# A change to a kernel

A Trainium2 kernel in Tile for eight cores. Each change is traced through the code before it is run; then its result is given, and at the end why.

## The inputs

From the reference program:

~~~python
D_MODEL = 1024
BATCH = 1
SEQ = 1024
DEPTH = 1
CHUNK = 64
RNN_WIDTH = 1024
RNN_HEADS = 8
RNN_HEAD_DIM = RNN_WIDTH // RNN_HEADS
CONV_WIDTH = 4
LRU_C = 8.0
SGU_WIDTH = 1024
SGU_GROUPS = 8
SGU_GROUP_DIM = SGU_WIDTH // SGU_GROUPS
SGU_BLOCK = 2 * CHUNK
D_FF = 3 * D_MODEL
FFN_CONV_WIDTH = 3
N_BRANCHES = 2
N_MOD = 6
EPS = 1e-6
IN_COLS = 2 * RNN_WIDTH + 2 * SGU_WIDTH + N_BRANCHES * D_MODEL
kernel_name = "hybrid_rglru_sgu_convffn_block"
_drawn_inputs = setup_float32
def setup_float32(seed: int = 0) -> dict:
    key = jax.random.key(0)
    ks = jax.random.split(key, 26)
    def nrm(k, shape, scale):
        return jax.random.normal(k, shape, jnp.float32) * scale
    a_c = jax.random.uniform(ks[12], (DEPTH, RNN_WIDTH), jnp.float32, 0.9, 0.999)
    s = a_c ** (1.0 / LRU_C)
    lru_lambda = jnp.log(s) - jnp.log1p(-s)
    return {
        "x": nrm(ks[0], (BATCH, SEQ, D_MODEL), 1.0),
        "c": nrm(ks[1], (BATCH, D_MODEL), 1.0),
        "w_ada": nrm(ks[2], (DEPTH, D_MODEL, N_MOD * D_MODEL), D_MODEL ** -0.5),
        "b_ada": nrm(ks[3], (DEPTH, N_MOD * D_MODEL), 0.02),
        "norm_mix_g": 1.0 + nrm(ks[4], (DEPTH, D_MODEL), 0.05),
        "w_in": nrm(ks[5], (DEPTH, D_MODEL, IN_COLS), D_MODEL ** -0.5),
        "rnn_conv_w": nrm(ks[6], (DEPTH, CONV_WIDTH, RNN_WIDTH), CONV_WIDTH ** -0.5),
        "rnn_conv_b": nrm(ks[7], (DEPTH, RNN_WIDTH), 0.02),
        "lru_w_a": nrm(ks[8], (DEPTH, RNN_HEADS, RNN_HEAD_DIM, RNN_HEAD_DIM), RNN_HEAD_DIM ** -0.5),
        "lru_b_a": nrm(ks[9], (DEPTH, RNN_WIDTH), 0.02),
        "lru_w_x": nrm(ks[10], (DEPTH, RNN_HEADS, RNN_HEAD_DIM, RNN_HEAD_DIM), RNN_HEAD_DIM ** -0.5),
        "lru_b_x": nrm(ks[11], (DEPTH, RNN_WIDTH), 0.02),
        "lru_lambda": lru_lambda,
        "sgu_ln_g": 1.0 + nrm(ks[13], (DEPTH, SGU_WIDTH), 0.05),
        "sgu_ln_b": nrm(ks[14], (DEPTH, SGU_WIDTH), 0.02),
        "sgu_w_s": nrm(ks[15], (DEPTH, SGU_GROUPS, SGU_BLOCK, SGU_BLOCK), SGU_BLOCK ** -0.5),
        "sgu_b_s": 1.0 + nrm(ks[16], (DEPTH, SGU_GROUPS, SGU_BLOCK), 0.1),
        "w_branch_a": nrm(ks[17], (DEPTH, RNN_WIDTH, D_MODEL), RNN_WIDTH ** -0.5),
        "w_branch_b": nrm(ks[18], (DEPTH, SGU_WIDTH, D_MODEL), SGU_WIDTH ** -0.5),
        "w_out": nrm(ks[19], (DEPTH, D_MODEL, D_MODEL), D_MODEL ** -0.5),
        "norm_ffn_g": 1.0 + nrm(ks[20], (DEPTH, D_MODEL), 0.05),
        "w_up": nrm(ks[21], (DEPTH, D_MODEL, 2 * D_FF), D_MODEL ** -0.5),
        "ffn_conv_w": nrm(ks[22], (DEPTH, FFN_CONV_WIDTH, 2 * D_FF), FFN_CONV_WIDTH ** -0.5),
        "ffn_conv_b": nrm(ks[23], (DEPTH, 2 * D_FF), 0.02),
        "w_down": nrm(ks[24], (DEPTH, D_FF, D_MODEL), D_FF ** -0.5),
        "norm_final_g": 1.0 + nrm(ks[25], (D_MODEL,), 0.05),
    }
def setup_float32(seed=0):
    import zlib
    import numpy as np
    out = dict(_drawn_inputs(seed))
    spreads = {}
    factors = {'lru_b_a': 38.301,
     'lru_b_x': 8.0,
     'sgu_ln_g': 6.996,
     'sgu_ln_b': 28.588,
     'ffn_conv_b': 6.072,
     'rnn_conv_b': 3.577,
     'sgu_b_s': 3.564,
     'norm_ffn_g': 2.725}
    for name, (base, spread) in spreads.items():
        noise = np.random.default_rng([zlib.crc32(name.encode()), seed]).standard_normal(out[name].shape)
        drawn = base * np.exp(spread * noise) if base else spread * noise
        out[name] = __import__('jax').numpy.asarray(drawn.astype(out[name].dtype))
    for name, factor in factors.items():
        out[name] = (out[name] * factor).astype(out[name].dtype)
    return out
def setup_inputs():
    return {k: jnp.asarray(v).astype(jnp.bfloat16) for k, v in setup_float32(0).items()}
~~~

## The kernel

This version passes the check below. Parts that the changes do not touch are left out, as marked.

~~~python
from concourse import mybir, bass, masks
from concourse.libnrt import PhysicalAddress, get_dma_mask_from_physical, logical_to_physical_core_id
BF = mybir.dt.bfloat16
F32 = mybir.dt.float32
AF = mybir.ActivationFunctionType
OP = mybir.AluOpType
SH = ("core_a", "core_b", "hbm")
EPS = 1e-6
def input_shard_spec():
    return {
        "rnn_conv_w": (None, None, SH),
        "rnn_conv_b": (None, SH),
        "lru_w_a": (None, SH, None, None),
        "lru_b_a": (None, SH),
        "lru_w_x": (None, SH, None, None),
        "lru_b_x": (None, SH),
        "lru_lambda": (None, SH),
        "sgu_ln_g": (None, SH),
        "sgu_ln_b": (None, SH),
        "sgu_w_s": (None, SH, None, None),
        "sgu_b_s": (None, SH, None),
    }
def kernel(tc, ins, outs):
    nc = tc.nc
    V, S, G, T = nc.vector, nc.scalar, nc.gpsimd, nc.tensor
    out = outs[0]
    def bc(ap, shape):
        return ap.to_broadcast(shape)
    def dep(later, earlier, reason):
        tc.add_manual_dep(
            later.ins, earlier.ins.name,
            mybir.DependencyInfo(mybir.DependencyClass.Sync, mybir.DependencyReason.DATA), reason=reason)
    with tc.sbuf_pool(name="sb", bufs=1) as pool, tc.psum_pool(name="ps", bufs=1) as pp, \
            tc.manual_schedule():
        def tl(shape, dt=BF, name=None, tag=None, bufs=None):
            kw = {}
            if tag is not None:
                kw["tag"] = tag
            if bufs is not None:
                kw["bufs"] = bufs
            return pool.tile(shape, dt, name=name, **kw)
        cnt = [0]
        def ps(tag="mm", shape=(128, 512), bufs=None, dt=F32):
            bufs = {"mm": 5, "bb": 2, "sm": 1}[tag]
            cnt[0] += 1
            return pp.tile(list(shape), dt, name=f"p{cnt[0]}_{tag}", tag=tag, bufs=bufs)
        e0r = tl([128, 8, 2], F32, "e0r")
        e1r = tl([128, 8, 4], F32, "e1r")
        str_ = [tl([128, 8, 24], F32, f"str{w}") for w in range(2)]
        yar = [tl([128, 8, 64], BF, f"yar{w}") for w in range(2)]
        ubr = [tl([128, 8, 64], BF, f"ubr{w}") for w in range(2)]
        tgr = [tl([128, 8, 2, 64], BF, f"tgr{w}") for w in range(2)]
        H2 = [tl([128, 8, 8, 64], BF, f"H2{w}") for w in range(2)]
        acr = [[tl([128, 8, 64], BF, f"acr{w}{j}") for j in range(3)] for w in range(2)]
        shared = [e0r, e1r, *str_, *yar, *ubr, *tgr, *H2, *acr[0], *acr[1]]
        with tc.collective(replica_groups=[list(range(8))], shared_outs=[s[:] for s in shared], sems=27) as cc:
            si = [0]
            groups = {}
            def xch(dst, src, a2a, grp=None, n=1):
                st = groups.setdefault(grp, [None, 0, []]) if grp else [None, 0, []]
                if st[0] is None:
                    st[0] = cc.sems[si[0]]
                    si[0] += 1
                if a2a:
                    pat = dict(rearrange="R p S f -> S p R f")
                else:
                    pat = dict(repeat="R p f -> S p R f")
                st[1] += cc.remote_dma_broadcast_einops(dst, src, remote_sem=st[0], **pat)
                st[2].append(dst)
                if len(st[2]) == n:
                    cc.wait_inc(st[0], st[1], acquire=st[2])
                return cc.last_trigger
            inflight = []
            def load(dst, src, nbytes, lim=1100000):
                d_ = nc.sync.dma_start(out=dst, in_=src)
                tot = nbytes
                for e, nb in reversed(inflight):
                    tot += nb
                    if tot > lim:
                        dep(d_, e, "bounded load depth")
                        break
                inflight.append((d_, nbytes))
                return d_
            X = ins["x"][0]
            wada = ins["w_ada"][0].rearrange("(k p) c -> p k c", p=128)
# ... lines 86 to 102 left out
            S.dma_start(out=rowsL[8:9, :], in_=ins["lru_lambda"][:, :])
            pid = nc.sync.partition_id()
            for w in range(2):
                load(xo[w * 64:(w + 1) * 64, :], xo_src[w, bass.ds(pid * 64, 64), :], 131072)
            ada1 = tl([128, 8, 256], BF, "ada1", tag="ada", bufs=2)
            for hh in range(2):
                load(ada1[:, 4 * hh:4 * hh + 4, :], wada[:, 4 * hh:4 * hh + 4, bass.ds(pid * 256, 256)], 262144,
                     lim=2000000)
            nc.sync.dma_start(out=rowsE[0:8, :], in_=ins["norm_mix_g"][0].rearrange("(a p) -> a p", p=128))
            nc.sync.dma_start(out=rowsE[8:10, :], in_=bada[bass.ds(pid * 2, 2), :])
            w_sec = {}
            winT = tl([128, 6144], BF, "winT", tag="win")
            def load_sec(nm, base, width):
                o = {"xr": 0, "zv": 1024, "gr": 2048, "zu": 3072, "g": 4096}[nm]
                w_sec[nm] = winT[:, o:o + 8 * width].rearrange("p (k c) -> p k c", k=8)
                return [load(w_sec[nm][:, 4 * h:4 * h + 4, :], win[:, 4 * h:4 * h + 4, bass.ds(pid * width + base, width)],
                             256000) for h in range(2)]
            load_sec("xr", 0, 128)
            first_w = load_sec("zv", 3072, 128)[0]
            nc.sync.dma_start(out=lwa[:], in_=ins["lru_w_a"][0, 0])
            nc.sync.dma_start(out=lwx[:], in_=ins["lru_w_x"][0, 0])
            nc.sync.dma_start(out=ws[:], in_=ins["sgu_w_s"][0, 0])
            gr_w = load_sec("gr", 1024, 128)[1]
            load_sec("g", 4096, 256)
            second_w = load_sec("zu", 2048, 128)[0]
            nc.sync.dma_start(out=rowsC[0:8, :], in_=ins["norm_ffn_g"][0].rearrange("(a p) -> a p", p=128))
            nc.sync.dma_start(out=rowsC[8:16, :], in_=ins["norm_final_g"][:].rearrange("(a p) -> a p", p=128))
            nc.sync.dma_start(out=rowsC[16:20, :], in_=bada[bass.ds(pid * 4 + 16, 4), :])
            nc.sync.dma_start(out=fcr[0:3], in_=fcw[:, :, bass.ds(pid * 384, 384)])
            nc.sync.dma_start(out=fcr[3:4], in_=fcb[:, :, bass.ds(pid * 384, 384)])
            def load_big(src, nm, tag):
                wt = tl([128, 8, 1024], BF, nm, tag=tag)
                s = src.rearrange("(k p) c -> p k c", p=128)
                for i in range(8):
                    load(wt[:, i, :], s[:, i, :], 262144)
                return wt
            wB = load_big(ins["w_branch_b"][0], "wB", "wb")
            wA = load_big(ins["w_branch_a"][0], "wA", "wa")
# ... lines 141 to 149 left out
            wu = tl([128, 8, 2, 384], BF, "wu")
            for kk in range(4):
                for s_ in range(2):
                    load(wu[:, 2 * kk:2 * kk + 2, s_, :], wup[:, 2 * kk:2 * kk + 2, s_, bass.ds(pid * 384, 384)],
                         200000)
            ones = tl([128, 512], BF, "ones")
            V.memset(ones[:], 1.0)
            identf = tl([128, 128], F32, "identf")
            masks.make_identity(nc, identf[:])
# ... lines 159 to 163 left out
            V.memset(mhalf[:], -0.5)
            epst = tl([128, 1], F32, "epst")
            V.memset(epst[:], EPS)
            dmy = tl([128, 2], F32, "dmy")
            V.memset(dmy[:], 0.5)
            for i, nm in enumerate(["rnn_conv_b", "lru_b_a", "lru_b_x"]):
                G.dma_start(out=rowsA[4 + i:5 + i, :], in_=ins[nm][:, :])
            G.dma_start(out=rowsA[0:4, :], in_=ins["rnn_conv_w"][0])
            def warm(n):
                p = ps("mm")
                for _ in range(n):
                    T.matmul(p[:], ones[:, 0:128], ones[:], start=True, stop=True)
            S.activation(dmy[:, 1:2], dmy[:, 0:1], AF.Gelu_apprx_tanh)
            warm(4)
            pL = ps("sm", bufs=2, dt=BF, shape=(128, 32))
            T.transpose(pL[:, 0:9], rowsL[:], ident[0:9, 0:9])
            colL = tl([128, 9], F32, "colL")
# ... lines 181 to 190 left out
            def own_rstd(w):
                b = slice(64 * w, 64 * w + 64)
                V.scalar_tensor_tensor(sqj[b, 0:512], xo[b, 0:512], 1.0 / 1024, xo[b, 0:512], OP.mult, OP.mult,
                                       accum_out=ssq[b, 0:1])
                S.activation(sqj[b, 512:1024], xo[b, 512:1024], AF.Square, scale=1.0 / 32, accum_out=ssq[b, 1:2])
                V.scalar_tensor_tensor(ssq[b, 0:1], ssq[b, 0:1], EPS, ssq[b, 1:2], OP.add, OP.add)
                G.tensor_tensor(ssq[b, 0:1], ssq[b, 0:1], mhalf[b, 0:1], OP.pow)
            def own_dg(w):
                b = slice(64 * w, 64 * w + 64)
                V.tensor_scalar(dg[b, :], ident[b, 64 * w:64 * w + 64], ssq[b, 0:1], None, OP.mult)
            own_rstd(0)
            own_dg(0)
            def ada_mm(wt, psum, n, col0):
                for q in range(n):
                    for k in range(8):
                        T.matmul(psum[:, col0 + q:col0 + q + 1], wt[:, k, q * 128:(q + 1) * 128], cact[:, k:k + 1],
                                 start=(k == 0), stop=(k == 7))
            e0s = tl([128, 2], F32, "e0s")
            xn = [tl([128, 8, 64], BF, f"xn{w}", tag="xn", bufs=2) for w in range(2)]
            def own_t(w):
                pn = [ps(t, shape=(128, 128 * n)) for t, n in (("bb", 1), ("mm", 1), ("mm", 2))]
                for k in range(8):
                    i = min(k // 2, 2)
                    T.matmul(pn[i][:, (k - 2 * i) * 64:(k - 2 * i + 1) * 64],
                             xo[64 * w:64 * w + 64, k * 128:(k + 1) * 128],
                             dg[64 * w:64 * w + 64, :], start=True, stop=True)
                return pn
            def own_ev(w, pn):
                r = [p_[:].rearrange("p (a b) -> p a b", b=64) for p_ in pn]
                S.activation(xn[w][:, 0:2, :], r[0], AF.Copy)
                if w == 1:
                    S.activation(xn[w][:, 2:4, :], r[1], AF.Copy)
                else:
                    V.tensor_copy(xn[w][:, 2:4, :], r[1])
                return S.activation(xn[w][:, 4:8, :], r[2], AF.Copy)
            def own_send(w, parts, after=None):
                for i_, (k0, k1) in enumerate(parts):
                    t_ = xch(H2[w][:, :, k0:k1, :].rearrange("p r k t -> p r (k t)"),
                             xn[w][:, k0:k1, :].rearrange("p k t -> p (k t)"), False,
                             *(("n1", 2) if w else ()))
                    if i_ == 0 and after is not None:
                        dep(t_, after, "loads first")
            own_ev(0, own_t(0))
            own_send(0, ((0, 2),))
            pm1 = ps("sm", bufs=2, shape=(128, 8))
            pA = ps("mm", dt=BF, shape=(128, 32))
# ... lines 237 to 243 left out
            pX = ps("bb", dt=BF, shape=(128, 1024), bufs=2)
# ... lines 245 to 260 left out
            hTs = {}
            def modulate(w, k, eng):
                h_ = tl([128, 512], BF, f"hT{w}{k}", tag=f"hT{k}", bufs=2)
                src = H2[w][:, :, k, :]
                dst = h_[:].rearrange("p (r t) -> p r t", t=64)
                if eng is S:
                    S.activation(dst, src, AF.Identity, bias=B1[:, k:k + 1], scale=A1[:, k:k + 1])
                else:
                    eng.tensor_scalar(dst, src, A1[:, k:k + 1], B1[:, k:k + 1], OP.mult, OP.add)
                hTs.setdefault(w, {})[k] = h_
            def sec_mm(w, nm, c0=0):
                p = ps("mm")
                for k in range(8):
                    T.matmul(p[:], w_sec[nm][:, k, c0:c0 + 128], hTs[w][k][:], start=(k == 0), stop=(k == 7))
                return p
# ... lines 276 to 278 left out
            def rnn_halo():
                V.tensor_scalar(hh[:], hx[:], cw[0], None, OP.mult)
                V.scalar_tensor_tensor(hh[:, 0:2], hx[:, 1:3], cw[1], hh[:, 0:2], OP.mult, OP.add)
                V.scalar_tensor_tensor(hh[:, 0:1], hx[:, 2:3], cw[2], hh[:, 0:1], OP.mult, OP.add)
            def rnn_mm(w):
                p = sec_mm(w, "xr")
                c1 = tl([128, 512], BF, f"c1{w}", tag="c1")
                S.activation(c1[:], p[:], AF.Identity, bias=cb, scale=cw[3])
                st8[w]["px"], st8[w]["c1"] = p, c1
            def rnn_cv(w):
                p, c1 = st8[w]["px"], st8[w]["c1"]
                xc = tl([128, 512], BF, f"xc{w}", tag="xc")
                if w == 1:
                    V.tensor_tensor(c1[:, 0:3], c1[:, 0:3], hh[:], OP.add)
                V.scalar_tensor_tensor(c1[:, 1:512], p[:, 0:511], cw[2], c1[:, 1:512], OP.mult, OP.add)
                V.scalar_tensor_tensor(c1[:, 2:512], p[:, 0:510], cw[1], c1[:, 2:512], OP.mult, OP.add)
                V.scalar_tensor_tensor(xc[:, 3:512], p[:, 0:509], cw[0], c1[:, 3:512], OP.mult, OP.add)
                V.tensor_copy(xc[:, 0:3], c1[:, 0:3])
                if w == 0:
                    V.tensor_copy(hx[:], p[:, 509:512])
                st8[w]["xc"] = xc
            def zv_mm(w):
                p = ps("mm")
                hT = hTs[w]
                for kh in range(2):
                    for t in range(4):
                        for k in range(4 * kh, 4 * kh + 4):
                            T.matmul(p[:, t * 128:(t + 1) * 128], hT[k][:, t * 128:(t + 1) * 128],
                                     w_sec["zv"][:, k, :], start=(t == 0 and k == 0), stop=(k == 7),
                                     skip_group_check=True)
                v = tl([128, 4, 128], BF, f"v{w}", tag="v", bufs=2)
                S.activation(v[:].rearrange("p a b -> p (a b)"), p[:], AF.Gelu_apprx_tanh)
                st8[w]["v"] = v
            def zv_stats(w):
                v = st8[w]["v"]
                st = tl([128, 24], F32, f"st{w}", tag="st", bufs=2)
                for t in range(4):
                    V.bn_stats(st[:, t * 6:(t + 1) * 6], v[:, t, :])
                xch(str_[w][:], st[:], False)
# ... lines 318 to 320 left out
                pr = ps("mm")
                T.matmul(pr[:], lwa[:], xc[:], start=True, stop=True)
                pi = ps("mm")
# ... lines 324 to 332 left out
            def rnn_exp(w):
                tr = st8[w]["tr"]
                S.activation(tr[:], tr[:], AF.Exp, bias=sp4[:], scale=sp4[:])
            def rnn_act(w):
                d = st8[w]
                tr, t_ = d["tr"], d["t_"]
                S.activation(t_[:], t_[:], AF.Sqrt, scale=0.25)
            def rnn_c1(w):
                d = st8[w]
                V.scalar_tensor_tensor(d["t_"][:], d["tr"][:], 1.0, d["t_"][:], OP.add, OP.mult)
                V.tensor_tensor(d["t_"][:], d["t_"][:], d["ti"][:], OP.mult)
            def rnn_c2(w):
                d = st8[w]
                h = tl([128, 512], F32, f"h{w}", tag="h")
                init = 0.0 if w == 0 else hcar[:]
                V.tensor_tensor_scan(h[:], d["tr"][:], d["t_"][:], init, OP.mult, OP.add)
                d["h"] = h
            def rnn_c3(w):
                d = st8[w]
                h = d["h"]
                yg = tl([128, 8, 64], BF, f"yg{w}", tag="yg", bufs=1)
                (G, V)[w].tensor_tensor(yg[:].rearrange("p a b -> p (a b)"), h[:], d["gr"][:], OP.mult)
                xch(yar[w][:], yg[:], True, f"b{w}", 3 - w)
                if w == 0:
                    V.tensor_copy(hcar[:], h[:, 511:512])
            def sec(w, nm, c0=0, key=None):
                st8[w]["p" + (key or nm)] = sec_mm(w, nm, c0)
            def gelu_of(w, nm):
                g = tl([128, 512], BF, f"{nm}_{w}", tag=f"gl{nm}", bufs=2)
                S.activation(g[:], st8[w]["p" + nm][:], AF.Gelu_apprx_tanh)
                st8[w][nm] = g
            def gate_mm(w, b):
                sec(w, "g", b * 128, f"g{b}")
            def gate_act(w, b):
                if b == 0:
                    st8[w]["tg"] = tl([128, 8, 2, 64], BF, f"tg{w}", tag="tg", bufs=1)
                tg = st8[w]["tg"]
                p = st8[w][f"pg{b}"]
                S.activation(tg[:, :, b, :], p[:].rearrange("p (s f) -> p s f", f=64), AF.Tanh, scale=0.5)
                if b == 1:
                    xch(tgr[w][:].rearrange("p s b f -> p s (b f)"), tg[:].rearrange("p s b f -> p s (b f)"), True,
                        f"b{w}", 3 - w)
            def sgu_norm1(w):
                mv = tl([128, 4, 2], F32, f"mv{w}", tag="mv")
                rs = tl([128, 4], F32, f"rs{w}", tag="rs")
                for t in range(4):
                    V.bn_aggr(mv[:, t, :], str_[w][:, :, t * 6:(t + 1) * 6])
                V.tensor_scalar(rs[:], mv[:, :, 1], EPS, None, OP.add)
                G.tensor_tensor(rs[:], rs[:], mhalf[:], OP.pow)
                st8[w]["mv"], st8[w]["rs"] = mv, rs
            def sgu_norm2(w):
                v, mv, rs = st8[w]["v"], st8[w]["mv"], st8[w]["rs"]
                for t in range(4):
                    G.tensor_scalar(v[:, t, :], v[:, t, :], mv[:, t, 0:1], rs[:, t:t + 1], OP.subtract, OP.mult)
            def mix_mm(w):
                v = st8[w]["v"]
                p = ps("mm")
                for t in range(4):
                    T.matmul(p[:, t * 128:(t + 1) * 128], v[:, t, :], wsT[:], start=True, stop=True)
                st8[w]["pmix"] = p
            def mix_ev(w):
                p = st8[w]["pmix"]
                sg = tl([128, 512], BF, f"sg{w}", tag="sg")
                V.scalar_tensor_tensor(sg[:].rearrange("p (a b) -> p a b", b=128),
                                       p[:].rearrange("p (a b) -> p a b", b=128), lng,
                                       bc(Cb[:, None, :], [128, 4, 128]), OP.mult, OP.add)
                ub = tl([128, 8, 64], BF, f"ub{w}", tag="ub", bufs=1)
                V.tensor_tensor(ub[:].rearrange("p a b -> p (a b)"), sg[:], st8[w]["zu"][:], OP.mult)
                xch(ubr[w][:], ub[:], True, *((f"b{w}", 3) if w == 0 else ()))
            for k, e_ in enumerate((V, V, V, G, V, V, V, V)):
                modulate(0, k, e_)
            own_dg(1)
            for i, nm in enumerate(["sgu_ln_g", "sgu_ln_b"]):
                G.dma_start(out=rowsB[i:1 + i, :], in_=ins[nm][:, :])
            G.dma_start(out=bsr[:], in_=ins["sgu_b_s"][0])
# ... lines 408 to 411 left out
            V.tensor_scalar(sp4[:], sp[:], -4.0, None, OP.mult)
            pP = ps("sm", dt=BF, shape=(128, 16))
            T.transpose(pP[:, 0:7], rowsA[:], ident[0:7, 0:7])
            colA = tl([128, 10], F32, "colA")
# ... lines 416 to 433 left out
            rnn_exp(0)
            pW = ps("sm", dt=BF, shape=(128, 136))
            T.transpose(pW[:, 0:128], ws[:], ident[:])
            T.transpose(pW[:, 128:130], rowsB[:], ident[0:2, 0:2])
# ... lines 438 to 440 left out
            gate_mm(0, 0)
            pC = ps("sm", bufs=2, shape=(128, 256))
            T.matmul(pC[:, 0:128], ones[:, 0:128], wsT[:], start=True, stop=True)
            T.matmul(pC[:, 128:256], ones[0:1, 0:128], bsr[:], start=True, stop=True)
            Cb = tl([128, 128], F32, "Cb")
            V.tensor_copy(Cb[:], pC[:, 128:256])
            V.scalar_tensor_tensor(Cb[:], pC[:, 0:128], lnb, Cb[:], OP.mult, OP.add)
            for k, e_ in enumerate((G, G, G, G, V, V, V, V)):
                modulate(1, k, e_)
            gate_act(0, 0)
# ... lines 451 to 453 left out
            sgu_norm2(0)
            rnn_act(0)
            rnn_c1(0)
            sec(0, "zu")
            pD = ps("sm", bufs=2, dt=BF, shape=(128, 64))
            T.transpose(pD[:, 0:20], rowsC[:], ident[0:20, 0:20])
            for i in range(6):
                T.transpose(pD[:, 20 + 4 * i:24 + 4 * i], fcr[:, i // 3, (i % 3) * 128:(i % 3 + 1) * 128],
                            ident[0:4, 0:4])
            colC = tl([128, 44], F32, "colC")
            V.tensor_copy(colC[:], pD[:, 0:44])
            gelu_of(0, "zu")
            rnn_mm(1)
            mix_mm(0)
            rnn_c2(0)
            rnn_c3(0)
            mix_ev(0)
            rnn_cv(1)
            zv_mm(1)
            zv_stats(1)
            sec(1, "gr")
            gelu_of(1, "gr")
            rnn_b(1)
            rnn_exp(1)
            rnn_act(1)
            sec(1, "zu")
            gelu_of(1, "zu")
            x2 = [tl([128, 8, 64], F32, f"x2{w}") for w in range(2)]
            r64 = lambda a: a.rearrange("p (a b) -> p a b", b=64)
            f3 = lambda a: a.rearrange("p a b c -> p (a b) c")
            def ws_half(p, wt, rhs, h, ms=range(4)):
                for m in ms:
                    for k in range(8):
                        T.matmul(p[:, m * 64:(m + 1) * 64], wt[:, k, (4 * h + m) * 128:(4 * h + m + 1) * 128],
                                 rhs[:, k, :], start=(k == 0), stop=(k == 7))
            mp = {}
            hs = (slice(0, 4), slice(4, 8))
            def branch_mm(w, b, halves=(0, 1), ms=range(4)):
                for h in halves:
                    if ms[0] == 0:
                        p = ps(("bb", "mm")[h], shape=(128, 256))
                        mp[(w, b, h)] = r64(p[:])
                        mp[(w, b, h, "p")] = p
                    ws_half(mp[(w, b, h, "p")], (wA, wB)[b], (yar, ubr)[b][w], h, ms)
            mpart = {}
            def m_mul(w, b, i, last=False):
                if i == 0:
                    mpart[(w, b)] = tl([128, 8, 64], F32, f"m{b}{w}", tag="F", bufs=3)
                    if last:
                        mp[w] = tl([128, 8, 64], BF, f"mm{w}", tag="m", bufs=2)
                tg = f3(tgr[w][:, 4 * b:4 * b + 4])
                V.scalar_tensor_tensor(mpart[(w, b)][:, hs[i], :], tg[:, hs[i], :], 1.0, mp[(w, b, i)], OP.add, OP.mult)
            def m_add(w, b, i):
                V.tensor_tensor(mp[w][:, hs[i], :], mpart[(w, b)][:, hs[i], :], mpart[(w, 1 - b)][:, hs[i], :], OP.add)
            def merge(w, b, last):
                for i in range(2):
                    m_mul(w, b, i, last)
                    if last:
                        m_add(w, b, i)
            def outproj(w):
                po = [ps(t, shape=(128, 256)) for t in ("bb", "mm")]
                for ph in ((0, 0), (0, 1), (1, 0), (1, 1)):
                    kh, mh = ph
                    for m in range(4):
                        for k in range(4 * kh, 4 * kh + 4):
                            T.matmul(po[mh][:, m * 64:(m + 1) * 64],
                                     wO[:, k, (4 * mh + m) * 128:(4 * mh + m + 1) * 128], mp[w][:, k, :],
                                     start=(m == 0 and k == 0), stop=(k == 7), skip_group_check=True)
                mp[(w, "o")] = po
            def addres(dst, po, gate, res, sq, nm):
                for i, h in enumerate(hs):
                    t1 = tl([128, 4, 64], F32, f"{nm}{i}", tag="H", bufs=2)
                    V.tensor_tensor(t1[:], r64(po[i][:]), bc(gate[:, h, None], [128, 4, 64]), OP.mult)
                    V.tensor_tensor(dst[:, h, :], t1[:], res[:, h, :], OP.add)
                    S.activation(sq[:, h, :], dst[:, h, :], AF.Square)
            def resid(w):
                sq = tl([128, 8, 64], BF, f"sq{w}", tag="sq", bufs=2)
                addres(x2[w], mp[(w, "o")], hg1, xoT[:, :, w, :], sq, f"bt{w}")
                mp[(w, "sq")] = sq
            def ymul(w):
                y = tl([128, 8, 64], F32, f"y{w}", tag="F", bufs=3)
                V.tensor_tensor(y[:], x2[w][:], bc(A2[:, :, None], [128, 8, 64]), OP.mult)
                mp[(w, "y")] = y
            def ssum(w):
                p = ps("sm", bufs=2, shape=(128, 64))
                for k in range(8):
                    T.matmul(p[:], ones[:, 0:128], mp[(w, "sq")][:, k, :], start=(k == 0), stop=(k == 7))
                rb = tl([128, 64], F32, f"rb{w}", tag="rb", bufs=2)
                S.activation(rb[:], p[:], AF.Sqrt, bias=epst[:], scale=1.0 / 1024)
                V.reciprocal(rb[:], rb[:])
                mp[(w, "rb")] = rb
                mp[(w, "h2")] = tl([128, 8, 64], BF, f"h2{w}", tag="h2", bufs=1)
            def h2_mul(w, h):
                y = mp[(w, "y")]
                V.tensor_tensor(y[:, h, :], y[:, h, :], bc(mp[(w, "rb")][:, None, :], [128, 4, 64]), OP.mult)
            def h2_add(w, h):
                h2 = mp[(w, "h2")]
                for k in range(h.start, h.stop):
                    op = S.activation(h2[:, k, :], mp[(w, "y")][:, k, :], AF.Identity, bias=B2[:, k:k + 1])
                xch(H2[w][:, :, h, :].rearrange("p r k t -> p r (k t)"),
                    h2[:, h, :].rearrange("p k t -> p (k t)"), False, *(("h1", 2) if w else ()))
                return op
            def h2_(w):
                for h in hs:
                    h2_mul(w, h)
                    h2_add(w, h)
# ... lines 560 to 564 left out
            B2 = tl([128, 8], F32, "B2")
            g2 = tl([128, 8], F32, "g2")
            r4 = lambda a: a.rearrange("p (a b) -> p a b", b=4)
            branch_mm(0, 0)
            merge(0, 1, False)
            merge(0, 0, True)
            pm2 = ps("sm", bufs=2, shape=(128, 8))
            for hh in range(2):
                ada_mm(ada2[hh], pm2, 2, 2 * hh)
            e1s = tl([128, 4], F32, "e1s")
            V.scalar_tensor_tensor(e1s[:], pm2[:, 0:4], 0.5, colC[:, 16:20], OP.mult, OP.add)
            xch(e1r[:], e1s[:], False)
            gate_mm(1, 0)
            gate_act(1, 0)
# ... lines 579 to 584 left out
            gate_act(1, 1)
            S.activation(dmy[:, 1:2], dmy[:, 0:1], AF.Sqrt)
            V.tensor_scalar(r4(hg1[:]), e1r[:, 0:2, :], 0.5, None, OP.mult)
            V.tensor_copy(r4(B2[:]), e1r[:, 2:4, :])
            V.scalar_tensor_tensor(r4(A2[:]), e1r[:, 4:6, :], 1.0, r4(colC[:, 0:8]), OP.add, OP.mult)
            V.tensor_copy(r4(g2[:]), e1r[:, 6:8, :])
            outproj(0)
            resid(0)
# ... lines 593 to 599 left out
            branch_mm(1, 0)
            h2_mul(0, hs[0])
            h2_add(0, hs[0])
            h2_mul(0, hs[1])
            h2_op = h2_add(0, hs[1])
            m_mul(1, 0, 0, True)
            m_add(1, 0, 0)
            m_mul(1, 0, 1)
            m_add(1, 0, 1)
            outproj(1)
            resid(1)
            wD = [None] * 3
            def load_down(j, tag):
                wt = tl([128, 8, 1024], BF, f"wD{j}", tag=tag)
                s = ins["w_down"][0].rearrange("(r j p) c -> j p r c", j=3, p=128)
                for i in range(8):
                    d_ = load(wt[:, i, :], s[j, :, i, :], 262144)
                    if i == j == 0:
                        dep(d_, h2_op, "exchange first")
                wD[j] = wt
            load_down(0, "wa")
            load_down(1, "wb")
            load_down(2, "wo")
            halo = [None] * 6
            zbs, cvs = {}, {}
            cc4 = lambda i, t: colC[:, 20 + 4 * i + t:21 + 4 * i + t]
            def up_mm(w, j, s_):
                i = s_ * 3 + j
                n = 6 * w + 2 * j + s_
                p = ps("mm")
                for k in range(8):
                    T.matmul(p[:], wu[:, k, s_, j * 128:(j + 1) * 128], H2[w][:, :, k, :],
                             start=(k == 0), stop=(k == 7))
                a = tl([128, 512], BF, f"fa{w}{i}", tag=["c1", "xc", "ti", "fa"][n % 4])
                S.activation(a[:], p[:], AF.Identity, bias=cc4(i, 3), scale=cc4(i, 2))
                zbs[(w, i)] = (p, a)
            def up_cv(w, j, s_):
                i = s_ * 3 + j
                p, a = zbs[(w, i)]
                if w == 1:
                    V.scalar_tensor_tensor(a[:, 0:1], halo[i][:, 1:2], cc4(i, 1), a[:, 0:1], OP.mult, OP.add)
                    V.scalar_tensor_tensor(a[:, 0:2], halo[i][:], cc4(i, 0), a[:, 0:2], OP.mult, OP.add)
                V.scalar_tensor_tensor(a[:, 1:512], p[:, 0:511], cc4(i, 1), a[:, 1:512], OP.mult, OP.add)
                V.scalar_tensor_tensor(a[:, 2:512], p[:, 0:510], cc4(i, 0), a[:, 2:512], OP.mult, OP.add)
                if w == 0:
                    halo[i] = tl([128, 2], F32, f"halo{i}")
                    V.tensor_copy(halo[i][:], p[:, 510:512])
                cvs[(w, i)] = a
            def up_gelu(w, j):
                g = tl([128, 512], BF, f"fg{w}{j}", tag=["sg", "fg"][(3 * w + j) % 2])
                S.activation(g[:], cvs[(w, j)][:], AF.Gelu_apprx_tanh)
                cvs[(w, j, "g")] = g
            def up_mul(w, j):
                ac = tl([128, 8, 64], BF, f"ac{w}{j}", tag="ac", bufs=3)
                V.tensor_tensor(ac[:].rearrange("p a b -> p (a b)"), cvs[(w, j, "g")][:], cvs[(w, 3 + j)][:], OP.mult)
                xch(acr[w][j][:], ac[:], True)
            def phaseC(w, j):
                up_mm(w, j, 0)
                up_cv(w, j, 0)
                up_mm(w, j, 1)
                up_gelu(w, j)
                up_cv(w, j, 1)
                up_mul(w, j)
            def down(p, w, j):
                nm = 8 // len(p)
                for m in range(8):
                    for k in range(8):
                        T.matmul(p[m // nm][:, (m % nm) * 64:(m % nm + 1) * 64],
                                 wD[j][:, k, m * 128:(m + 1) * 128], acr[w][j][:, k, :],
                                 start=(j == 0 and m % nm == 0 and k == 0), stop=(j == 2 and k == 7),
                                 skip_group_check=True)
            late = []
            xz = [tl([128, 8, 64, 2], BF, f"xz{w}") for w in range(2)]
            f2 = lambda a: a.rearrange("p a b -> p (a b)")
            def final_a(w, p):
                sq = tl([128, 8, 64, 2], BF, f"fsq{w}", tag="fsq", bufs=1)
                n, nm = len(p), 8 // len(p)
                for i in range(n):
                    h = slice(nm * i, nm * i + nm)
                    hf = (nm * i) // 4
                    x3 = xz[w][:, h, :, hf]
                    if w == 1 and i == n - 1:
                        for m in range(nm):
                            V.scalar_tensor_tensor(xz[w][:, nm * i + m, :, hf], p[i][:, m * 64:(m + 1) * 64],
                                                   g2[:, nm * i + m:nm * i + m + 1], x2[w][:, nm * i + m, :],
                                                   OP.mult, OP.add)
                        S.activation(sq[:, h, :, 0], x3, AF.Square)
                        V.tensor_tensor(sq[:, h, :, 1], x3, x3, OP.mult)
                    else:
                        t1 = tl([128, nm, 64], F32, f"ft{w}{i}", tag="H", bufs=2)
                        V.tensor_tensor(t1[:], r64(p[i][:]), bc(g2[:, h, None], [128, nm, 64]), OP.mult)
                        V.tensor_tensor(x3, t1[:], x2[w][:, h, :], OP.add)
                        for d in range(2):
                            S.activation(sq[:, h, :, d], x3, AF.Square)
                return sq
            def final_b(w, sq):
                pt = [ps("mm", shape=(128, 256)) for _ in range(2)]
                p2 = ps("sm", bufs=2, shape=(128, 8))
                for ks in (range(6), range(6, 8)):
                    for k in ks:
                        hf, kk = k // 4, k % 4
                        T.matmul(pt[kk // 2][:, (kk % 2) * 128:(kk % 2 + 1) * 128], f2(xz[w][:, k]),
                                 dgF[:, k, :], start=(kk % 2 == 0 and hf == 0), stop=(hf == 1),
                                 skip_group_check=True)
                    for k in ks:
                        T.matmul(p2[:, 0:1], f2(sq[:, k]), ones[:, 0:1], start=(k == 0), stop=(k == 7))
                rv = tl([128, 1], F32, f"frv{w}", tag="frv", bufs=2)
                S.activation(rv[:], p2[:, 0:1], AF.Sqrt, bias=epst[:], scale=1.0 / 1024)
                V.reciprocal(rv[:], rv[:])
                o = tl([128, 512], BF, f"o{w}", tag="o", bufs=1)
                S.activation(o[:, 0:256], pt[0][:], AF.Copy, scale=rv[:])
                V.tensor_scalar(o[:, 256:512], pt[1][:], rv[:], None, OP.mult)
                fr = H2[w][:].rearrange("p r k t -> p r (k t)")
                grps = (((1, 8),),) if w == 0 else (((4, 5),), ((5, 6), (1, 2)), ((2, 3),), ((6, 7), (3, 4)), ((7, 8),))
                sems = cc.sems[si[0]:si[0] + len(grps)]
                si[0] += len(grps)
                for arm in tc.SwitchCoreId([mybir.EngineType.Pool], n=256):
                    rank = arm.logical % 8
                    phys = [logical_to_physical_core_id(arm.logical - rank + r, arm.node_id_4, trn_type="TRN2")
                            for r in range(8)]
                    mask = [get_dma_mask_from_physical(p_, phys[0]) for p_ in phys]
                    pa = PhysicalAddress.from_phys(phys[0])
                    for sem, grp in zip(sems, grps):
                        if rank == 0:
                            cc.wait_inc(sem, sum(bin(mask[r]).count("1") for r0, r1 in grp for r in range(r0, r1)),
                                        acquire=[fr[:, r0:r1, :] for r0, r1 in grp])
                        elif any(r0 <= rank < r1 for r0, r1 in grp):
                            cc.remote_dma(fr[:, rank, :], o[:], remote_sem=sem, pid=pa.pnc,
                                          routing_id=pa.rid, dma_engine_mask=mask[rank])
                for n_, (r0, r1) in enumerate(((0, 1), *(g_ for grp in grps for g_ in grp))):
                    dst = out[0, w * 512 + r0 * 64:w * 512 + r1 * 64, :].rearrange("(r i) (h c) -> (i h) r c", i=64, h=2)
                    src = o[:, None, :] if r0 == 0 else fr[:, r0:r1, :]
                    eng = (nc.sync, nc.scalar)[w * (n_ % 2)]
                    if w == 1 and r0:
                        late.append((eng, dst, src))
                    else:
                        eng.dma_start(out=dst, in_=src)
            up_mm(0, 0, 0)
            ssum(1)
            S.activation(dmy[:, 1:2], dmy[:, 0:1], AF.Gelu_apprx_tanh)
            ymul(1)
            up_cv(0, 0, 0)
            up_mm(0, 0, 1)
            h2_(1)
            up_gelu(0, 0)
            up_cv(0, 0, 1)
            up_mul(0, 0)
            dgF = tl([128, 8, 128], BF, "dgF")
            for w in range(2):
                G.memset(xz[w][:], 0.0)
            for k in range(8):
                G.tensor_scalar(dgF[:, k, :], ident[:], colC[:, 8 + k:9 + k], None, OP.mult)
            phaseC(0, 1)
            phaseC(0, 2)
            phaseC(1, 0)
            phaseC(1, 1)
            pd0 = [ps(t, shape=(128, 256)) for t in ("bb", "mm")]
            down(pd0, 0, 0)
            phaseC(1, 2)
            down(pd0, 0, 1)
            down(pd0, 0, 2)
            f0 = final_a(0, pd0)
            pd1 = [ps(t, shape=(128, 128)) for t in ("bb", "mm", "mm", "bb")]
            down(pd1, 1, 0)
            final_b(0, f0)
            down(pd1, 1, 1)
            down(pd1, 1, 2)
            f1 = final_a(1, pd1)
            final_b(1, f1)
        for eng, dst, src in late:
            eng.dma_start(out=dst, in_=src)
~~~

## The check

Each version is built for the chip and then run in the instruction-level simulator with its race detector on. The run must end, and the outputs must be finite and agree with the reference within bounds. A version can fail by a data race, a semaphore race, a deadlock, NaN or inf, wrong values, a read of memory that it has not written, or a refusal by the build. The simulator fills memory that was never written with NaN and refuses most reads of bytes that still belong to an earlier tile. Tile gives a tile its slot at its first write; tiles of one tag take their slots in the order in which the code first writes them, while other ready work may be reordered; a deadlock over slots is found when the kernel is built. The race detector takes semaphore waits and drains, with what follows from them, as order. Queue order serves between TensorE's matmuls and transposes, except in the row-tile case below; on another engine it does not order a compute instruction's write after an earlier compute instruction's read, whatever the distance. It also counts as data races, when nothing orders them, two engines on one PSUM bank and 32-partition quadrant, reads included; two matmuls from different row tiles of one tiling mode into one bank and quadrant; and two Pool instructions in which different Q7 cores both read or both write the same 16 partitions, the cores being counted from each operand's start partition. A wait on an engine's compute instruction covers its earlier compute instructions. Most reads of SBUF or PSUM bytes last written under another tensor's name are refused, padding included.

## Change 1, to the kernel above

~~~diff
--- before.py
+++ after.py
@@ -50,10 +50,13 @@
         yar = [tl([128, 8, 64], BF, f"yar{w}") for w in range(2)]
         ubr = [tl([128, 8, 64], BF, f"ubr{w}") for w in range(2)]
         tgr = [tl([128, 8, 2, 64], BF, f"tgr{w}") for w in range(2)]
-        H2 = [tl([128, 8, 8, 64], BF, f"H2{w}") for w in range(2)]
-        acr = [[tl([128, 8, 64], BF, f"acr{w}{j}") for j in range(3)] for w in range(2)]
-        shared = [e0r, e1r, *str_, *yar, *ubr, *tgr, *H2, *acr[0], *acr[1]]
-        with tc.collective(replica_groups=[list(range(8))], shared_outs=[s[:] for s in shared], sems=27) as cc:
+        Ht = tl([128, 2, 8, 8, 64], BF, "Ht")
+        H2 = [Ht[:, w] for w in range(2)]
+        acX = [tl([128, 8, 128], BF, f"acX{j}") for j in range(3)]
+        frA = Ht[0:80].rearrange("p w r k t -> p (w r k t)").rearrange("p (r c) -> p r c", c=1024)
+        frB = tl([96, 8, 512], BF, "frB")
+        shared = [e0r, e1r, *str_, *yar, *ubr, *tgr, Ht, *acX, frB]
+        with tc.collective(replica_groups=[list(range(8))], shared_outs=[s[:] for s in shared], sems=29) as cc:
             si = [0]
             groups = {}
             def xch(dst, src, a2a, grp=None, n=1):
@@ -478,7 +481,8 @@
             rnn_act(1)
             sec(1, "zu")
             gelu_of(1, "zu")
-            x2 = [tl([128, 8, 64], F32, f"x2{w}") for w in range(2)]
+            x2t = tl([128, 8, 128], F32, "x2t")
+            x2 = [x2t[:, :, 64 * w:64 * w + 64] for w in range(2)]
             r64 = lambda a: a.rearrange("p (a b) -> p a b", b=64)
             f3 = lambda a: a.rearrange("p a b c -> p (a b) c")
             def ws_half(p, wt, rhs, h, ms=range(4)):
@@ -652,7 +656,7 @@
             def up_mul(w, j):
                 ac = tl([128, 8, 64], BF, f"ac{w}{j}", tag="ac", bufs=3)
                 V.tensor_tensor(ac[:].rearrange("p a b -> p (a b)"), cvs[(w, j, "g")][:], cvs[(w, 3 + j)][:], OP.mult)
-                xch(acr[w][j][:], ac[:], True)
+                xch(acX[j][:, :, 64 * w:64 * w + 64], ac[:], True)
             def phaseC(w, j):
                 up_mm(w, j, 0)
                 up_cv(w, j, 0)
@@ -660,57 +664,24 @@
                 up_gelu(w, j)
                 up_cv(w, j, 1)
                 up_mul(w, j)
-            def down(p, w, j):
-                nm = 8 // len(p)
+            def down(p, t0, t1, j):
+                nm, n = 8 // len(p), t1 - t0
                 for m in range(8):
                     for k in range(8):
-                        T.matmul(p[m // nm][:, (m % nm) * 64:(m % nm + 1) * 64],
-                                 wD[j][:, k, m * 128:(m + 1) * 128], acr[w][j][:, k, :],
+                        T.matmul(p[m // nm][:, (m % nm) * n:(m % nm + 1) * n],
+                                 wD[j][:, k, m * 128:(m + 1) * 128], acX[j][:, k, t0:t1],
                                  start=(j == 0 and m % nm == 0 and k == 0), stop=(j == 2 and k == 7),
                                  skip_group_check=True)
             late = []
-            xz = [tl([128, 8, 64, 2], BF, f"xz{w}") for w in range(2)]
             f2 = lambda a: a.rearrange("p a b -> p (a b)")
-            def final_a(w, p):
-                sq = tl([128, 8, 64, 2], BF, f"fsq{w}", tag="fsq", bufs=1)
-                n, nm = len(p), 8 // len(p)
-                for i in range(n):
-                    h = slice(nm * i, nm * i + nm)
-                    hf = (nm * i) // 4
-                    x3 = xz[w][:, h, :, hf]
-                    if w == 1 and i == n - 1:
-                        for m in range(nm):
-                            V.scalar_tensor_tensor(xz[w][:, nm * i + m, :, hf], p[i][:, m * 64:(m + 1) * 64],
-                                                   g2[:, nm * i + m:nm * i + m + 1], x2[w][:, nm * i + m, :],
-                                                   OP.mult, OP.add)
-                        S.activation(sq[:, h, :, 0], x3, AF.Square)
-                        V.tensor_tensor(sq[:, h, :, 1], x3, x3, OP.mult)
-                    else:
-                        t1 = tl([128, nm, 64], F32, f"ft{w}{i}", tag="H", bufs=2)
-                        V.tensor_tensor(t1[:], r64(p[i][:]), bc(g2[:, h, None], [128, nm, 64]), OP.mult)
-                        V.tensor_tensor(x3, t1[:], x2[w][:, h, :], OP.add)
-                        for d in range(2):
-                            S.activation(sq[:, h, :, d], x3, AF.Square)
-                return sq
-            def final_b(w, sq):
-                pt = [ps("mm", shape=(128, 256)) for _ in range(2)]
-                p2 = ps("sm", bufs=2, shape=(128, 8))
-                for ks in (range(6), range(6, 8)):
-                    for k in ks:
-                        hf, kk = k // 4, k % 4
-                        T.matmul(pt[kk // 2][:, (kk % 2) * 128:(kk % 2 + 1) * 128], f2(xz[w][:, k]),
-                                 dgF[:, k, :], start=(kk % 2 == 0 and hf == 0), stop=(hf == 1),
-                                 skip_group_check=True)
-                    for k in ks:
-                        T.matmul(p2[:, 0:1], f2(sq[:, k]), ones[:, 0:1], start=(k == 0), stop=(k == 7))
-                rv = tl([128, 1], F32, f"frv{w}", tag="frv", bufs=2)
-                S.activation(rv[:], p2[:, 0:1], AF.Sqrt, bias=epst[:], scale=1.0 / 1024)
+            xa = tl([128, 8, 80], BF, "xa")
+            xb = tl([128, 8, 48, 2], BF, "xb")
+            def final_rstd(p2, n, nm):
+                rv = tl([n, 1], F32, nm)
+                S.activation(rv[:], p2[0:n, 0:1], AF.Sqrt, bias=epst[0:n, :], scale=1.0 / 1024)
                 V.reciprocal(rv[:], rv[:])
-                o = tl([128, 512], BF, f"o{w}", tag="o", bufs=1)
-                S.activation(o[:, 0:256], pt[0][:], AF.Copy, scale=rv[:])
-                V.tensor_scalar(o[:, 256:512], pt[1][:], rv[:], None, OP.mult)
-                fr = H2[w][:].rearrange("p r k t -> p r (k t)")
-                grps = (((1, 8),),) if w == 0 else (((4, 5),), ((5, 6), (1, 2)), ((2, 3),), ((6, 7), (3, 4)), ((7, 8),))
+                return rv
+            def send0(fr, o, grps):
                 sems = cc.sems[si[0]:si[0] + len(grps)]
                 si[0] += len(grps)
                 for arm in tc.SwitchCoreId([mybir.EngineType.Pool], n=256):
@@ -726,11 +697,76 @@
                         elif any(r0 <= rank < r1 for r0, r1 in grp):
                             cc.remote_dma(fr[:, rank, :], o[:], remote_sem=sem, pid=pa.pnc,
                                           routing_id=pa.rid, dma_engine_mask=mask[rank])
+            def finalA_a(p):
+                sq = tl([128, 8, 80], BF, "fsqA")
+                for i, h in enumerate(hs):
+                    t1 = tl([128, 4, 80], F32, f"ftA{i}", tag="HA", bufs=2)
+                    V.tensor_tensor(t1[:], p[i][:].rearrange("p (a b) -> p a b", b=80),
+                                    bc(g2[:, h, None], [128, 4, 80]), OP.mult)
+                    V.tensor_tensor(xa[:, h, :], t1[:], x2t[:, h, 0:80], OP.add)
+                    S.activation(sq[:, h, :], xa[:, h, :], AF.Square)
+                return sq
+            def finalA_b(sq):
+                pt = [ps("mm", shape=(128, 512)) for _ in range(2)]
+                p2 = ps("sm", bufs=2, shape=(128, 8))
+                for k in range(8):
+                    T.matmul(pt[k // 4][0:80, (k % 4) * 128:(k % 4 + 1) * 128], xa[:, k, :], dgF[:, k, :],
+                             start=True, stop=True)
+                for k in range(8):
+                    T.matmul(p2[0:80, 0:1], sq[:, k, :], ones[:, 0:1], start=(k == 0), stop=(k == 7))
+                rv = final_rstd(p2, 80, "frvA")
+                o = tl([80, 1024], BF, "oA")
+                S.activation(o[:, 0:512], pt[0][0:80, :], AF.Copy, scale=rv[:])
+                V.tensor_scalar(o[:, 512:1024], pt[1][0:80, :], rv[:], None, OP.mult)
+                send0(frA, o, (((1, 4),), ((4, 6),), ((6, 8),)))
+                for r0, r1 in ((0, 1), (1, 4), (4, 6), (6, 8)):
+                    src = o[:, None, :] if r0 == 0 else frA[:, r0:r1, :]
+                    for b, i0, i1 in ((0, 0, 64), (512, 64, 80)):
+                        dst = out[0, b + r0 * 64:b + r1 * 64, :].rearrange("(r i) c -> i r c", i=64)
+                        nc.sync.dma_start(out=dst[0:i1 - i0], in_=src[i0:i1])
+            def finalB_a(p):
+                sq = tl([128, 8, 48, 2], BF, "fsqB")
+                for i in range(4):
+                    h, hf = slice(2 * i, 2 * i + 2), i // 2
+                    x3 = xb[:, h, :, hf]
+                    if i == 3:
+                        for m in range(2):
+                            V.scalar_tensor_tensor(xb[:, 2 * i + m, :, hf], p[i][:, m * 48:(m + 1) * 48],
+                                                   g2[:, 2 * i + m:2 * i + m + 1], x2t[:, 2 * i + m, 80:128],
+                                                   OP.mult, OP.add)
+                        S.activation(sq[:, h, :, 0], x3, AF.Square)
+                        V.tensor_tensor(sq[:, h, :, 1], x3, x3, OP.mult)
+                    else:
+                        t1 = tl([128, 2, 48], F32, f"ftB{i}", tag="HB", bufs=2)
+                        V.tensor_tensor(t1[:], p[i][:].rearrange("p (a b) -> p a b", b=48),
+                                        bc(g2[:, h, None], [128, 2, 48]), OP.mult)
+                        V.tensor_tensor(x3, t1[:], x2t[:, h, 80:128], OP.add)
+                        for d in range(2):
+                            S.activation(sq[:, h, :, d], x3, AF.Square)
+                return sq
+            def finalB_b(sq):
+                pt = [ps("mm", shape=(128, 256)) for _ in range(2)]
+                p2 = ps("sm", bufs=2, shape=(128, 8))
+                for ks in (range(6), range(6, 8)):
+                    for k in ks:
+                        hf, kk = k // 4, k % 4
+                        T.matmul(pt[kk // 2][0:96, (kk % 2) * 128:(kk % 2 + 1) * 128], f2(xb[:, k]),
+                                 dgF[:, k, :], start=(kk % 2 == 0 and hf == 0), stop=(hf == 1),
+                                 skip_group_check=True)
+                    for k in ks:
+                        T.matmul(p2[0:96, 0:1], f2(sq[:, k]), ones[:, 0:1], start=(k == 0), stop=(k == 7))
+                rv = final_rstd(p2, 96, "frvB")
+                o = tl([96, 512], BF, "oB")
+                S.activation(o[:, 0:256], pt[0][0:96, :], AF.Copy, scale=rv[:])
+                V.tensor_scalar(o[:, 256:512], pt[1][0:96, :], rv[:], None, OP.mult)
+                grps = (((4, 5),), ((5, 6), (1, 2)), ((2, 3),), ((6, 7), (3, 4)), ((7, 8),))
+                send0(frB, o, grps)
                 for n_, (r0, r1) in enumerate(((0, 1), *(g_ for grp in grps for g_ in grp))):
-                    dst = out[0, w * 512 + r0 * 64:w * 512 + r1 * 64, :].rearrange("(r i) (h c) -> (i h) r c", i=64, h=2)
-                    src = o[:, None, :] if r0 == 0 else fr[:, r0:r1, :]
-                    eng = (nc.sync, nc.scalar)[w * (n_ % 2)]
-                    if w == 1 and r0:
+                    dst = out[0, 512 + r0 * 64 + 16:512 + r0 * 64 + 64, :].rearrange(
+                        "(r i) (h c) -> (i h) r c", i=48, h=2)
+                    src = o[:, None, :] if r0 == 0 else frB[:, r0:r1, :]
+                    eng = (nc.sync, nc.scalar)[n_ % 2]
+                    if r0:
                         late.append((eng, dst, src))
                     else:
                         eng.dma_start(out=dst, in_=src)
@@ -745,26 +781,24 @@
             up_cv(0, 0, 1)
             up_mul(0, 0)
             dgF = tl([128, 8, 128], BF, "dgF")
-            for w in range(2):
-                G.memset(xz[w][:], 0.0)
+            G.memset(xb[:], 0.0)
             for k in range(8):
                 G.tensor_scalar(dgF[:, k, :], ident[:], colC[:, 8 + k:9 + k], None, OP.mult)
             phaseC(0, 1)
             phaseC(0, 2)
             phaseC(1, 0)
             phaseC(1, 1)
-            pd0 = [ps(t, shape=(128, 256)) for t in ("bb", "mm")]
-            down(pd0, 0, 0)
             phaseC(1, 2)
-            down(pd0, 0, 1)
-            down(pd0, 0, 2)
-            f0 = final_a(0, pd0)
-            pd1 = [ps(t, shape=(128, 128)) for t in ("bb", "mm", "mm", "bb")]
-            down(pd1, 1, 0)
-            final_b(0, f0)
-            down(pd1, 1, 1)
-            down(pd1, 1, 2)
-            f1 = final_a(1, pd1)
-            final_b(1, f1)
+            pdA = [ps(t, shape=(128, 320)) for t in ("bb", "mm")]
+            for j in range(3):
+                down(pdA, 0, 80, j)
+            fA = finalA_a(pdA)
+            pdB = [ps(t, shape=(128, 96)) for t in ("bb", "mm", "mm", "bb")]
+            down(pdB, 80, 128, 0)
+            finalA_b(fA)
+            down(pdB, 80, 128, 1)
+            down(pdB, 80, 128, 2)
+            fB = finalB_a(pdB)
+            finalB_b(fB)
         for eng, dst, src in late:
             eng.dma_start(out=dst, in_=src)
~~~

### Trace

1. Hunks, in order.
 - Tiles: `H2` becomes two views of one tile `Ht`. `acr` becomes `acX[j]` of 128 tokens. `frA` is a view of `Ht[0:80]`, `frB` is a new [96, 8, 512] shared tile, and `sems` goes from 27 to 29.
 - `x2` becomes two views of `x2t`.
 - `up_mul` sends into a 64-column half of `acX[j]`.
 - `down` takes a token range. `xz`, `final_a` and `final_b` go; `xa`, `xb`, `final_rstd`, `send0`, `finalA_*` and `finalB_*` come.
 - `G.memset` covers `xb` only.
 - The tail computes tokens 0:80, then 80:128.

2. Semaphore count. The removed code took 1 group for w=0 and 5 for w=1, so 6. The new code takes 3 for A and 5 for B, so 8. The difference is 2, and 29 - 27 = 2. The `xch` calls keep their number. Each new group has its own semaphore from `cc.sems[si[0]:si[0] + len(grps)]`, so no two groups share one.

3. Does `frA` have the right size? `Ht` holds 2*8*8*64 = 8192 elements per partition, which is 8 rows of 1024. Rows 0 to 3 lie on `H2[0]` and rows 4 to 7 on `H2[1]`. `oA` is [80, 1024], so `fr[:, rank, :]` and `o[:]` agree.

4. Can a peer's write into rank 0's `frA` land while rank 0 still reads `H2[1]`? The last reads are `up_mm(1, 2, 1)`. Its PSUM feeds `a`, then `up_cv`, then `up_mul`, then the `xch` into `acX[2][:, :, 64:128]`. A peer's `down(pdA, 0, 80, 2)` reads columns 0:80, which include 64:80 of that half, so it needs the wait that counts rank 0's share. Its `oA` follows that matmul. Rank 0's TensorE reads therefore precede the peer's send. Earlier w=0 reads are covered too, as matmuls complete in program order. This closes.

5. Token mapping of A. Column t is (w = t//64, i = t%64). Columns 0:64 go to `out[0, r*64 + i]`. Columns 64:80 go to `out[0, 512 + r*64 + 0..15]` by `dst[0:16]` and `src[64:80]`. For group (1, 4), both sides are [64, 3, 1024], then [16, 3, 1024]. Correct.

6. Token mapping of B. The slice runs from `512 + r0*64 + 16` to `512 + r0*64 + 64`, which names only `r0`. Is any group wider than one rank? (0,1), (4,5), (5,6), (1,2), (2,3), (6,7), (3,4) and (7,8) are all single, giving 48 rows and (i h) = 96 partitions. `f2(xb[:, k])` is 48*2 columns in the same order. Correct.

7. PSUM for `down`. For A, n=80 and nm=4, so m=0 takes columns 0:80, m=3 takes 240:320, and m=4 starts the second tile. That is 1280 bytes in one bank. `start` is set only at j=0, k=0 and m=0 or 4. The Trainium skill's PSUM page says such a first matmul clears the bits of the whole bank, so later slices overwrite once and then add. For B, nm=2 and n=48, with starts at m=0, 2, 4 and 6, one per tile. Correct.

8. PSUM for the finals. In `finalA_b`, each k writes its own 128 columns with start and stop, so nothing accumulates across the clear; 80 rows are written and 0:80 read. In `finalB_b`, starts fall on k=0 and k=2, one per `pt` tile. The zero half of `xb` keeps hf=0 and hf=1 rows apart, with `G.memset(xb[:], 0.0)` first. ScalarE reads `pt[0]` and VectorE `pt[1]`, in different banks.

9. Slots. `mm` has 5: one for `pdA`, two for `pdB` and two for `pt`. `bb` has 2: `pdA[0]`, `pdB[0]`, then `pdB[3]`, which needs `pdA[0]` released by `finalA_a`, issued earlier. No cycle. The later `pt` pair reuses slots whose readers come earlier.

10. Views of `x2t`. `addres` writes `dst[:, h, :]` as [128, 4, 64] for both w, so all 128 columns exist before `finalA_a` reads 0:80 and `finalB_a` reads 80:128. Legal operands.

11. Space. Added: `frB` 8 KiB plus the final tiles; removed: `xz`, `fsq` and `o`. Net growth is about 13 KiB, but the total cannot be formed with tiles left out.

12. Who writes `frB` before it is read? The name occurs in `shared`, in `send0(frB, o, grps)` and in `src = o[:, None, :] if r0 == 0 else frB[:, r0:r1, :]`. In `send0` the only writes are `cc.remote_dma(fr[:, rank, :], ...)` with `pid=pa.pnc`, where `pa` comes from `phys[0]`, so all bytes go to rank 0. The `wait_inc` stands under `if rank == 0`.

13. Do the reads stand under that condition too? The output loop and the `late` loop lie outside `SwitchCoreId`. On rank 3, for example, `late` issues a DMA from `frB[:, 4:5, :]`. On rank 3 no instruction and no peer has written those bytes. The earlier version read `fr = H2[w][:]`, which the broadcasts had filled on every rank, so its non-zero ranks moved stale but written data. `frA` keeps that property, because `Ht` is filled everywhere. `frB` does not.

14. Could an unprinted line fill it? `frB` is a new name introduced by the diff, and no added line memsets it. Left-out lines are unchanged and cannot name it. Whether `shared_outs` alone makes the bytes count as written is not shown. On ranks 1 to 7, then, seven DMAs each read 96 x 512 elements that nothing wrote, in a simulator that fills such memory with NaN.

15. On rank 0, rows 1 to 7 of `frB` are all covered by the five groups, and row 0 is sent from `o`, so rank 0's result is right. The fault shows only if the other ranks' reads, or their outputs, are examined.

16. Weighing. The reuse of `Ht` as a landing area looks riskiest and is closed by the `acX[2]` wait in step 4. Arithmetic, banks and indices hold. What remains is certain on every schedule: ranks 1 to 7 read `frB`, which is unwritten there. The forecast is a refused read of never-written memory. The reservation is that those ranks' outputs, already wrong in the passing version, may go unexamined along with the copy that feeds them.

Verdict before the run: it reads memory that it has not written, or goes out of bounds (chance of passing: 40 in 100).

### Result

The version read memory that it had not written, or went out of bounds.

~~~text
concourse.bass_interp.WorkerFailure: Worker process crashed during simulation: 2 (exit code 1), 3 (exit code 1), 4 (exit code 1), 5 (exit code 1), 6 (exit code 1), 7 (exit code 1), 8 (exit code 1)
Worker 2 raised RuntimeError: Attempt to read data for sbuf tensor frB_116 (id: 20) accessed memory that's uninitialized
(The other workers' errors are in this exception's `raised`, and on stderr.)
~~~

## Trying a fix

Steps 12 to 14 found it: the unwritten `frB_116` of the message is the new landing tile, and workers 2 to 8 fit ranks 1 to 7. A fill is needed on every rank, ordered before any peer's write into rank 0; before the Pool multiply of `rnn_c3(0)` it is.

~~~diff
--- before.py
+++ after.py
@@ -456,4 +456,5 @@
             gate_act(0, 1)
             sgu_norm2(0)
+            G.memset(frB[:], 0.0)
             rnn_act(0)
             rnn_c1(0)
~~~

Every rank now writes all of `frB`. The send of `yg` waits for Pool's multiply, hence for the earlier memset; each peer's TensorE has waited for that send by `branch_mm(0, 0)`, before the matmuls that feed `oB`. Rank 0's zeros therefore precede the landings. Semaphores and space stay the same. Risks are a local write into a shared tile that the collective treats specially, and an ordering or value fault that the crash hid. Chance of passing: 82 in 100.

The patched version passed the check.

The pass confirms that a fill on every rank removes the refused read and that no other fault was hidden behind it; the patched version was not run on a chip. The bytes are now written, and the order before the landings comes from waits that were already there. Beyond that the fill only quiets the check: rank 0's landings overwrite rows 1 to 7 of its zeros, so its output is the same, and ranks 1 to 7 still copy a buffer that never receives results, now as zeros. It gives up no part of the change. The alternative, issuing the receive-side copies on rank 0 only, was not tried.

## Why change 1 failed

The rule is the check's: most reads of memory that has not been written are refused, a DMA's read of its SBUF source among them, and it holds on each core for that core's own memory. In the passing kernel the same unconditional read took `fr = H2[w][:]`, which the broadcasts had filled on every rank. `frA` keeps that protection as a view of `Ht`; `frB` lost it. By the code, a chip would only copy stale bytes into the other ranks' `out`; not run.

The trace in hindsight. The forecast was right. Steps 12 and 13 decided it, and they hold. The result settles step 14's open point, whether "`shared_outs` alone makes the bytes count as written": it does not. It also settles step 16's reservation that the copy "may go unexamined": the read itself is refused, whatever becomes of those ranks' outputs.

Step 11's "Net growth is about 13 KiB" holds. Per partition, `frB` adds 8192 bytes, `acX` and `acr` are equal, and the printed final tiles grow by 4864 bytes: `xa`, `xb`, `fsqA`, `fsqB`, `oA` and `oB` hold 8704 bytes against 7168 for `xz`, `fsq` and `o`, while `HA` and `HB` add 3328. The sum is 12.75 KiB. The patched version adds no tile to it.

To carry over. When a receive buffer is filled only on some ranks, check whether its reads run on the others too, and who writes those bytes there first.
